# A change to a kernel

A Trainium2 kernel in raw Bass. Each change is traced through the code before it is run; then its result is given, and at the end why.

## The inputs

From the reference program:

~~~python
D_MODEL = 1024
BATCH = 1
SEQ = 256
DEPTH = 1
CONV_CH = 512
CONV_WIDTH = 31
N_HEADS = 8
HEAD_DIM = 64
ATTN_W = N_HEADS * HEAD_DIM
MOBA_BLOCK = 256
MOBA_TOPK = 3
Q_CHUNK = 128
N_EXPERTS = 32
TOP_K = 4
D_FF = D_MODEL
SWIGLU_LIMIT = 7.0
SWIGLU_ALPHA = 1.702
MOE_ROWS = 256
N_IN = 2 * CONV_CH + 3 * ATTN_W + 2 * D_MODEL
EPS = 1e-6
kernel_name = "hybrid_conformer_moba_moe_block"
_drawn_inputs = setup_inputs
def setup_inputs(seed: int = 0) -> dict:
    key = jax.random.key(seed)
    ks = jax.random.split(key, 20)
    L, D, C, A, E, F = DEPTH, D_MODEL, CONV_CH, ATTN_W, N_EXPERTS, D_FF
    n = jax.random.normal
    f32 = jnp.float32
    return {
        "x": n(ks[0], (BATCH, SEQ, D), f32),
        "norm1_g": 1.0 + 0.01 * n(ks[1], (L, D), f32),
        "w_in": n(ks[2], (L, D, N_IN), f32) * D ** -0.5,
        "b_gates": 0.01 * n(ks[3], (L, 2 * D), f32),
        "conv_dw": n(ks[4], (L, CONV_WIDTH, C), f32) * CONV_WIDTH ** -0.5,
        "conv_dw_b": 0.01 * n(ks[5], (L, C), f32),
        "conv_ln_g": 1.0 + 0.01 * n(ks[6], (L, C), f32),
        "conv_ln_b": 0.01 * n(ks[7], (L, C), f32),
        "w_conv_out": n(ks[8], (L, C, D), f32) * C ** -0.5,
        "q_norm_g": 1.0 + 0.01 * n(ks[9], (L, HEAD_DIM), f32),
        "k_norm_g": 1.0 + 0.01 * n(ks[10], (L, HEAD_DIM), f32),
        "w_attn_out": n(ks[11], (L, A, D), f32) * A ** -0.5,
        "w_out": n(ks[12], (L, D, D), f32) * D ** -0.5,
        "norm2_g": 1.0 + 0.01 * n(ks[13], (L, D), f32),
        "w_router": n(ks[14], (L, D, E), f32) * D ** -0.5,
        "b_router": 0.01 * n(ks[15], (L, E), f32),
        "w_up_gate": n(ks[16], (L, E, D, 2 * F), f32) * D ** -0.5,
        "b_up_gate": 0.01 * n(ks[17], (L, E, 2 * F), f32),
        "w_down": n(ks[18], (L, E, F, D), f32) * F ** -0.5,
        "b_down": 0.01 * n(ks[19], (L, E, D), f32),
    }
def setup_inputs(seed=0):
    import zlib
    import numpy as np
    out = dict(_drawn_inputs(seed))
    spreads = {}
    factors = {'norm1_g': 2.987,
     'b_gates': 8.0,
     'conv_dw_b': 8.72,
     'conv_ln_g': 68.217,
     'conv_ln_b': 76.35,
     'q_norm_g': 22.674,
     'k_norm_g': 8.0,
     'b_router': 10.332,
     'b_up_gate': 25.768,
     'b_down': 95.153,
     'norm2_g': 12.052}
    for name, (base, spread) in spreads.items():
        noise = np.random.default_rng([zlib.crc32(name.encode()), seed]).standard_normal(out[name].shape)
        drawn = base * np.exp(spread * noise) if base else spread * noise
        out[name] = __import__('jax').numpy.asarray(drawn.astype(out[name].dtype))
    for name, factor in factors.items():
        out[name] = (out[name] * factor).astype(out[name].dtype)
    return out
~~~

## The kernel

This version passes the check below. Parts that the changes do not touch are left out, as marked.

~~~python
import concourse.bass as bass
from concourse import mybir
from contextlib import ExitStack
F32 = mybir.dt.float32
F32R = mybir.dt.float32r
I32 = mybir.dt.int32
U32 = mybir.dt.uint32
ALU = mybir.AluOpType
ACT = mybir.ActivationFunctionType
AX = mybir.AxisListType
P = 128
T = 256
MT = T // P
D = 1024
KD = D // P
CC = 512
KC = CC // P
TAPS = 31
HEADS = 8
HD = 64
E = 32
TOPK = 4
FF = 1024
LIMIT = 7.0
ALPHA = 1.702
EPS = 1e-6
SLOTS = 32
REP = P // SLOTS
WIDE = 64
MAX_TILES = T // SLOTS
ITEMS = TOPK * T // SLOTS + E
T_FIRST, T_EXPERT, T_TILE, T_ORDER = 0, E + 1, E + 1 + ITEMS, E + 1 + 2 * ITEMS
TABLE = T_ORDER + E
WIDE_FIRST, WIDE_EVERY = 7, 4
GROUPS = 9
UPS = 2
DOWNS = 1
DOWNK = KD // DOWNS
UPK = KD // UPS
FAR = 1e30
def hybrid_block(nc, x, norm1_g, w_in, b_gates, conv_dw, conv_dw_b, conv_ln_g, conv_ln_b, w_conv_out,
# ... lines 42 to 44 left out
    with ctx:
        def sb(name, shape, dt=F32):
            return ctx.enter_context(nc.sbuf_tensor(name, shape, dt))
        def sem(name):
            return ctx.enter_context(nc.semaphore(name))
        def sb_placed(name, columns):
            t = sb(name, [P, columns])
            return t, nc.sbuf_base - 4 * columns
        UP_EVEN, EVEN_AT = sb_placed("up_even", KD * 2 * FF)
        UP_ODD, ODD_AT = sb_placed("up_odd", KD * 2 * FF)
        DOWN_EVEN, DOWN_AT = sb_placed("down_even", KD * D)
        DOWN_ODD, ODD_DOWN_AT = sb_placed("down_odd", KD * D)
        up = [r[:, :].rearrange("p (k n) -> p k n", k=KD) for r in (UP_EVEN, UP_ODD)]
        down = [r[:, :].rearrange("p (k n) -> p k n", k=KD) for r in (DOWN_EVEN, DOWN_ODD)]
        REG_U, REG_E = DOWN_ODD[:, 0:2048], DOWN_ODD[:, 4096:8192]
        E_AT = ODD_DOWN_AT + 4 * 4096
        REG_H = sb("reg_h", [P, 2048])
        REG_M = sb("reg_m", [P, 1280])
        REG_R = sb("reg_r", [P, 1152])
        slots = [REG_E, DOWN_EVEN[:, 0:4096], DOWN_EVEN[:, 4096:8192]]
        def part(name, at, column, n):
            return nc.alloc_sbuf_tensor_at(name, [P, n], F32R, offset=at + 4 * column)
        w_lo = [part("w_lo0", E_AT, 0, 4096), part("w_lo1", DOWN_AT, 0, 4096), part("w_lo2", DOWN_AT, 4096, 4096)]
        w_hi = [part("w_hi0", EVEN_AT, 0, 4096), part("w_hi1", EVEN_AT, 4096, 4096)]
        u_r = [part(n, EVEN_AT, 8192 + 2048 * i, 2048)[:, :].rearrange("p (k t) -> p k t", k=KD)
               for i, n in enumerate(("u_hi", "u_lo"))]
# ... lines 71 to 74 left out
        def tmp(at, n, **kw):
            v = UP_ODD[:, at:at + n]
            return v.rearrange("p (a b) -> p a b", **kw) if kw else v
# ... lines 78 to 95 left out
        mixT = uT
        u2T = uT
        def features(m):
            return hx[:, m, :].rearrange("t (f k) -> t k f", k=KD)
# ... lines 100 to 107 left out
        ACT_A, ACT_B, ACT_C = [REG_M[:, 256 * i:256 * i + 256] for i in range(3)]
        actT = REG_R[:, 896:1152].rearrange("p (r s) -> p r s", r=KD)
        XT = REG_R[:, 0:KD * SLOTS].rearrange("p (k s) -> p k s", k=KD)
# ... lines 111 to 114 left out
        gT = sb("gates_t", [2 * E, T])
        wr = REG_M[:, 0:KD * E].rearrange("p (k e) -> p k e", k=KD)
        ident = sb("ident", [P, P])
# ... lines 118 to 138 left out
        gate = sb("gate", [P, MT, E])
# ... lines 140 to 145 left out
        before = REG_M[0:E, 562:562 + E]
        at_turn = REG_M[0:E, 594:594 + E + 1]
        exp_col = REG_M[0:E, 630:630 + 3]
        by_turn = REG_M[0:E, 627:627 + 2]
        later = REG_M[0:E, 629:629 + 1]
        cum = sb("cum", [1, TABLE], I32)
# ... lines 152 to 155 left out
        bup = sb("bup", [P, 512])
        sel = sb("sel", [P, P])
# ... lines 158 to 161 left out
        qg, kg = par[:, 28:29], par[:, 29:30]
        bank = [ctx.enter_context(nc.psum_tensor(f"bank{i}", [P, 512], F32)) for i in range(8)]
        UP, ROWS, GA, YB = bank[0:4]
        def up_columns(a, k, q):
            return up[a][:, k, :].rearrange("p (g f) -> p g f", g=2)[:, :, 256 * q:256 * q + 256]
        S_BANKS, T_BANK, O_BANK = bank[4:6], bank[6], bank[7]
        PAR_BANK, RSTD_BANK = bank[4:6]
        acc = bank[4:8]
        def sems(names):
            return [sem(n) for n in names.split()]
        par_in, g1_in, small_in, bup_in, bdown_in, out_sem = sems("par_in g1_in small_in bup_in bdown_in out_sem")
# ... lines 173 to 181 left out
        bank_full = [sem(f"bank_full{i}") for i in range(4)]
        bank_free = [sem(f"bank_free{i}") for i in range(4)]
        ssx, rstd_ready, rstd_row, par_full, par_ready = sems("ssx rstd_ready rstd_row par_full par_ready")
        w_hi_ready, w_lo_ready, u_hi_ready, u_lo_ready = sems("w_hi_ready w_lo_ready u_hi_ready u_lo_ready")
        mix_hi, mix_lo, cv_hi, cv_lo, o_hi = sems("mix_hi mix_lo cv_hi cv_lo o_hi")
# ... lines 187 to 190 left out
        gates_ready, mix_ready, out_half = sems("gates_ready mix_ready out_half")
        std2, rstd2, v0_ready, expg, tab_ready = sems("std2 rstd2 v0_ready expg tab_ready")
        eqg_ready, gate_ready, wide_ready, cum_ready = sems("eqg_ready gate_ready wide_ready cum_ready")
        hot_built, rest_built, sel_ready, gathered, rows_turned = sems("hot_built rest_built sel_ready gathered rows_turned")
        xt_ready, scattered_left, scattered, hotT_full, hotT_ready = sems("xt_ready scattered_left scattered hotT_full hotT_ready")
        up_done = [sem(f"up_done{c}") for c in range(UPS)]
        down_done = [sem(f"down_done{c}") for c in range(DOWNS)]
# ... lines 198 to 204 left out
        ATT_W, CONV_W, OUT_W = GROUPS, GROUPS + 1, GROUPS + 2
# ... lines 206 to 210 left out
        for half in range(2):
            stream.append((wout[:, :, 512 * half:512 * half + 512],
                           slots[(OUT_W + half) % 3].rearrange("p (k n) -> p k n", k=KD)))
        def w_parts(i):
            k = stream[i][1].shape[1]
            return [t[:, :].rearrange("p (k n) -> p k n", k=k) for t in (w_hi[i % 2], w_lo[i % 3])]
        def half_of(i, w, b):
            if i >= OUT_W:
                return w[:, b * KD // 2:(b + 1) * KD // 2, :]
            n = w.shape[2] // 2
            return w[:, :, b * n:(b + 1) * n]
        def arrived(eng, i):
            eng.wait_ge(slot_in[i % 3], 16 * (i // 3 + (1 if i % 3 else 0)))
        U_XT = 0
        U_G = U_XT + 4
        def group_use(i, b):
            b += 2 * i
            return U_G + b + (b > 15) + (b > 16)
        U_MEAN, U_VAR = U_G + 16, U_G + 18
        U_ATT = U_G + 2 * GROUPS + 2
        U_CONV = U_ATT + 4
        U_OUT = U_CONV + 4
        U_U2T = U_OUT + 4
        U_LOG = U_U2T + 4
        U_TAB = U_LOG + 1
        U_WIDE = U_TAB + 2
        U_GT = U_TAB + 3
        U_KEYS = U_TAB + 4
        U_TURN = U_TAB + 6
        U_ENDS = U_TAB + 8
        U_ITEMS = U_TAB + 10
        SCORES = 2
        EXPS = SCORES + 1
        LAST_USE = [group_use(i, 1) for i in range(GROUPS)] + [U_ATT + 3, U_CONV + 3, U_OUT + 1, U_OUT + 3]
        def full(eng, u):
            eng.wait_ge(bank_full[u % 4], u // 4 + 1)
        def freed(eng, u):
            eng.wait_ge(bank_free[u % 4], u // 4 + 1)
        def used(eng, i):
            full(eng, LAST_USE[i])
        @block.sync
        def _(sp):
            for m in range(MT):
                sp.dma_start(hx[:, m, :], x[m * P:(m + 1) * P, :]).then_inc(x_in[m], 16)
            def up_part(a, c, n):
                return (UP_EVEN, UP_ODD)[a][:, n * c:n * c + n]
            def down_part(a, c, n):
                return (DOWN_EVEN, DOWN_ODD)[a][:, n * c:n * c + n]
            def load_up(a, c, e):
                n = 4 * FF
                sp.dma_start(up_part(a, c, n), w_up_gate[e, :, :].rearrange("(p k) n -> p (k n)", k=KD)[:, n * c:n * c + n]
                             ).then_inc(up_in[a][c // 2], 16)
            def load_up_row(a, k, e):
                n = 2 * FF
                sp.dma_start(up_part(a, k, n), w_up_gate[e, :, :].rearrange("(p k) n -> p (k n)", k=KD)[:, n * k:n * k + n]
                             ).then_inc(up_in[a][k // UPK], 16)
            def load_down(a, c, e):
                n = 2 * D
                sp.dma_start(down_part(a, c, n), w_down[e, :, :].rearrange("(p r) n -> p (r n)", r=KD)[:, n * c:n * c + n]
                             ).then_inc(down_in[a][0], 16)
            for i, (src, dst) in enumerate(stream):
# ... lines 272 to 283 left out
                if i == 5:
                    load_up(0, 3, 0)
                    for q in range(4):
                        sp.dma_start(bup[q * E:(q + 1) * E, :].rearrange("e (g f) -> e g f", g=2),
                                     b_up_gate.rearrange("e (g h f) -> e g h f", g=2, h=4)[:, :, q, :]).then_inc(bup_in, 16)
                if i == CONV_W:
                    sp.wait_ge(pv_done, HEADS)
# ... lines 291 to 312 left out
            load_down(1, 3, 1)
            full(sp, U_LOG)
            load_down(1, 0, 1)
            sp.wait_ge(cum_ready, 1)
            def expert_of(t):
                return sp.value_load(cum[0:1, bass.ds(t + T_ORDER, 1)], min_val=0, max_val=E - 1)
            def items_before(t):
                return sp.value_load(cum[0:1, bass.ds(t + T_FIRST, 1)], min_val=1, max_val=ITEMS - 1)
            def fetch_up(a, e, items):
                n = UPK * 2 * FF
                for c in range(UPS):
                    sp.wait_ge(up_done[c], items)
                    sp.dma_start(up_part(a, c, n), w_up_gate[bass.ds(e, 1), :, :].rearrange("e (p k) n -> p (e k n)", k=KD)[:, n * c:n * c + n]
                                 ).then_inc(up_in[a][c], 16)
            def fetch_up_sooner(a, e, items):
                n = UPK // 2 * 2 * FF
                for c in range(2 * UPS):
                    sp.wait_ge(*((up_quarter, items) if c == 0 else (up_done[c // 2], items)))
                    sp.dma_start(up_part(a, c, n), w_up_gate[bass.ds(e, 1), :, :].rearrange("e (p k) n -> p (e k n)", k=KD)[:, n * c:n * c + n]
                                 ).then_inc(up_in[a][c // 2], 16)
            def fetch_down(a, e, items):
                n = DOWNK * D
                for c in range(DOWNS):
                    sp.wait_ge(down_done[c], items)
                    sp.dma_start(down_part(a, c, n), w_down[bass.ds(e, 1), :, :].rearrange("e (p r) n -> p (e r n)", r=KD)[:, n * c:n * c + n]
                                 ).then_inc(down_in[a][c], 16)
            def fetch_last_down(a, e, items):
                n = 2 * D
                sp.wait_ge(down_done[DOWNS - 1], items)
                for c in range(4):
                    sp.dma_start(down_part(a, c, n), w_down[bass.ds(e, 1), :, :].rearrange("e (p r) n -> p (e r n)", r=KD)[:, n * c:n * c + n]
                                 ).then_inc(last_in[c], 16)
            def fetch(t, a, down, up=fetch_up):
                items = items_before(t - 1)
                e = expert_of(t)
                up(a, e, items)
                down(a, e, items)
            fetch(2, 0, fetch_down, fetch_up_sooner)
            fetch(3, 1, fetch_down)
            with sp.Fori(2, E // 2 - 1) as pair:
                for a in range(2):
# ... lines 354 to 401 left out
        def _(act):
            steps = [0]
            def step(ins):
                steps[0] += 1
                ins.then_inc(act_step, 1)
                act.wait_ge(act_step, steps[0])
# ... lines 408 to 422 left out
            def weights_high(i, b):
                if i == 0:
                    for c in range(4):
                        act.wait_ge(g0_in[c], 16)
                else:
                    arrived(act, i)
                nc.scalar.activation(half_of(i, w_parts(i)[0], b), half_of(i, stream[i][1], b), ACT.Identity).then_inc(w_hi_ready, 1)
# ... lines 430 to 463 left out
            def gate_bank(b, func):
                u = group_use(5, b)
                full(act, u)
                for c in range(2):
                    k = 2 * b + c
                    ins = nc.scalar.activation(gates[:, k, :], bank[u % 4][:, c * T:(c + 1) * T], func, bias=bgc[:, k:k + 1])
                ins.then_inc(bank_free[u % 4], 1)
# ... lines 471 to 522 left out
            for b in range(4):
                act.wait_ge(mix_ready, b + 1)
                if b == 0:
                    full(act, LAST_USE[GROUPS - 1])
                nc.scalar.activation(u_r[0][:, 2 * b:2 * b + 2, :], mixT[:, 2 * b:2 * b + 2, :], ACT.Identity).then_inc(mix_hi, 1)
            full(act, U_CONV + 3)
            for b in range(2):
# ... lines 530 to 535 left out
            for m in range(MT):
                freed(act, U_OUT + 2 + m)
                step(nc.scalar.activation(junk2[:, 512:1024], hx[:, m, 512:1024], ACT.Square, accum_out=st[:, 12 + m:13 + m]))
                nc.scalar.activation(st[:, 14 + m:15 + m], st[:, 12 + m:13 + m], ACT.Sqrt, bias=st[:, 20 + m:21 + m], scale=1.0 / D).then_inc(std2, 1)
            nc.scalar.activation(mx[:, 0, 0:1], epst[:], ACT.Exp)
            act.wait_ge(v0_ready, 1)
            for m in range(MT):
                ins = nc.scalar.activation(gt4[:, m, :], top[:, m, 0:TOPK], ACT.Exp, bias=st[:, 16 + m:17 + m],
                                           accum_out=st[:, 18 + m:19 + m])
            ins.then_inc(expg, 1)
            full(act, U_GT)
            nc.scalar.activation(gT[:], bank[U_GT % 4][0:2 * E, 0:T], ACT.Identity).then_inc(bank_free[U_GT % 4], 1)
            act.wait_ge(cum_ready, 1)
            for half in range(2):
                act.dma_start(bdown[half * E:(half + 1) * E, :], b_down[:, 512 * half:512 * half + 512]).then_inc(bdown_in, 16)
            items = act.value_load(cum[0:1, E:E + 1], min_val=1, max_val=ITEMS - 1)
            with act.Fori(0, items) as n:
# ... lines 553 to 557 left out
                for half in range(2):
                    r = slice(half * 64, half * 64 + 64)
                    nc.scalar.activation(ys[0:64, half, :], YB[r, :], ACT.Identity, scale=gslot[r, :]).then_inc(y_high, 1)
            for half, done in enumerate((scattered_left, scattered)):
                act.wait_ge(done, items + 1)
                nc.scalar.activation(outs[:, 0, 512 * half:512 * half + 512], acc[half][:], ACT.Identity).then_inc(out_first, 1)
                act.wait_ge(out_first, half + 1)
                act.dma_start(out[0:P, 512 * half:512 * half + 512], outs[:, 0, 512 * half:512 * half + 512]).then_inc(out_sem, 16)
        @block.vector
        def _(dve):
            steps = [0]
            def done(ins):
                steps[0] += 1
                ins.then_inc(dve_step, 1)
                return steps[0]
            def step(ins):
                dve.wait_ge(dve_step, done(ins))
            nc.vector.memset(ys[:].bitcast(F32), 0.0).then_inc(y_ready, 2)
            nc.vector.memset(hotT[:].bitcast(F32), 0.0).then_inc(hotT_ready, 1)
# ... lines 577 to 592 left out
            def weights_low(i, b):
                hi, lo = w_parts(i)
                dve.wait_ge(w_hi_ready, 2 * i + b)
                nc.vector.tensor_tensor(half_of(i, lo, b), half_of(i, stream[i][1], b), half_of(i, hi, b).bitcast(F32),
                                        ALU.subtract).then_inc(w_lo_ready, 1)
# ... lines 598 to 654 left out
            def attention_low(c):
                dve.wait_ge(o_hi, c + 1)
                nc.vector.tensor_tensor(ao_r[1][:, c, :], O_BANK[:, 0:T], ao_r[0][:, c, :].bitcast(F32), ALU.subtract).then_inc(o_read, 1)
# ... lines 658 to 685 left out
            nc.vector.scalar_tensor_tensor(xc, bank[U_MEAN % 4][:, 0:T].unsqueeze(1).to_broadcast([P, KC, T]), -1.0 / CC, cv,
                                           ALU.mult, ALU.add).then_inc(bank_free[U_MEAN % 4], 1)
            freed(dve, U_MEAN)
            nc.vector.tensor_tensor(sq, xc, xc, ALU.mult).then_inc(sqr_ready, 1)
# ... lines 690 to 699 left out
            def conv_half(t, b):
                return t[:, 2 * b:2 * b + 2, :]
# ... lines 702 to 705 left out
            for b in range(2):
                dve.wait_ge(cT_ready, b + 1)
                dve.wait_ge(cv_hi, b + 1)
                nc.vector.tensor_tensor(conv_half(cv_r[1], b), conv_half(cv, b), conv_half(cv_r[0], b).bitcast(F32), ALU.subtract).then_inc(cv_lo, 1)
            weights_low(CONV_W, 1)
            for b in range(4):
                u = U_ATT + b
                full(dve, u)
                freed(dve, LAST_USE[GROUPS - 1])
                nc.vector.tensor_tensor(mixT[:, 2 * b:2 * b + 2, :], bank[u % 4][:].rearrange("p (a b) -> p a b", a=2),
                                        gates[:, 8 + 2 * b:10 + 2 * b, :], ALU.mult).then_inc(bank_free[u % 4], 1)
            for b in range(2):
                weights_low(OUT_W, b)
            def mix_low(b):
                dve.wait_ge(mix_hi, b + 1)
                m = slice(2 * b, 2 * b + 2)
                nc.vector.tensor_tensor(u_r[1][:, m, :], mixT[:, m, :], u_r[0][:, m, :].bitcast(F32), ALU.subtract).then_inc(mix_lo, 1)
            for b in range(4):
                u = U_CONV + b
                full(dve, u)
                if b >= 1:
                    dve.wait_ge(mix_ready, b)
                nc.vector.tensor_tensor(prod, bank[u % 4][:].rearrange("p (a b) -> p a b", a=2),
                                        gates[:, 2 * b:2 * b + 2, :], ALU.mult).then_inc(bank_free[u % 4], 1)
                freed(dve, u)
                freed(dve, U_ATT + b)
                nc.vector.tensor_tensor(mixT[:, 2 * b:2 * b + 2, :], mixT[:, 2 * b:2 * b + 2, :], prod, ALU.add).then_inc(mix_ready, 1)
                if b >= 1:
                    mix_low(b - 1)
            mix_low(3)
            for b in range(2):
                weights_low(OUT_W + 1, b)
            def add_to_h(n, m):
                u = U_OUT + 2 * n + m
                full(dve, u)
                hs = hx[:, m, n * 512:(n + 1) * 512]
                nc.vector.tensor_tensor(hs, hs, bank[u % 4][:], ALU.add).then_inc(bank_free[u % 4], 1)
            for m in range(MT):
                add_to_h(0, m)
            for m in range(MT):
                add_to_h(1, m)
                for b in range(2):
                    u = U_U2T + 2 * m + b
                    full(dve, u)
                    nc.vector.tensor_tensor(u2T[:, 4 * b:4 * b + 4, m * P:(m + 1) * P],
                                            bank[u % 4][:].rearrange("p (a b) -> p a b", a=4),
                                            g2c[:, 4 * b:4 * b + 4].unsqueeze(2).to_broadcast([P, 4, P]),
                                            ALU.mult).then_inc(bank_free[u % 4], 1)
            dve.wait_ge(std2, MT)
            nc.vector.reciprocal(st[:, 6:8], st[:, 14:16]).then_inc(rstd2, 1)
            dve.wait_ge(rstd2, 1)
            def build_hot(slot, e):
                for m in range(MT):
                    nc.vector.tensor_scalar(hot[:, m, :], slot, pos[:, m, e], st[:, 6 + m:7 + m], ALU.is_equal, ALU.mult).then_inc(hot_built, 1)
            def build_rest(slot, e):
                for m in range(MT):
                    nc.vector.tensor_scalar(hotg[:, m, :].rearrange("p (r s) -> p r s", r=REP),
                                            slot.unsqueeze(1).to_broadcast([P, REP, SLOTS]),
                                            pos[:, m, e], None, ALU.is_equal).then_inc(rest_built, 1)
                    nc.vector.tensor_scalar(gcur[:, m:m + 1], gate[:, m, e], 1.0, None, ALU.mult).then_inc(rest_built, 1)
            def build_sel(e):
                nc.vector.tensor_scalar(sel[:], quarter_of[:], pick[:, e], None, ALU.mult).then_inc(sel_ready, 1)
# ... lines 768 to 803 left out
            slot_starts = iota[0:E, 0:T].rearrange("e (k s) -> e k s", s=SLOTS)[:, 1:MAX_TILES, 0]
            nc.vector.tensor_scalar(steps_over[:, 1:MAX_TILES], slot_starts, cn, None, ALU.is_lt).then_inc(bank_free[U_TAB % 4], 1)
            freed(dve, U_TAB)
            step(nc.vector.tensor_reduce(exp_col[:, 0:1], steps_over[:], AX.X, ALU.add))
# ... lines 808 to 811 left out
            step(nc.vector.tensor_scalar(key[:, 2:3], key[:, 1:2], key[:, 0:1], wide[:], ALU.subtract, ALU.mult))
            nc.vector.tensor_tensor(key[:, 3:4], key[:, 2:3], key[:, 0:1], ALU.add).then_inc(bank_free[U_WIDE % 4], 1)
            freed(dve, U_WIDE)
            def rows_turn(n, rows):
                dve.wait_ge(gathered, n + 1)
                nc.vector.transpose(XT, rows[:, 0:256].rearrange("p (f k) -> p k f", k=KD)).then_inc(rows_turned, 1)
            def rows_scale(n):
                dve.wait_ge(rows_turned, n + 1)
                nc.vector.tensor_tensor(XT, XT, g2c[:].unsqueeze(2).to_broadcast([P, KD, SLOTS]), ALU.mult).then_inc(xt_ready, 1)
# ... lines 821 to 823 left out
            step(nc.vector.tensor_reduce(turn[:], before[:], AX.X, ALU.add))
            nc.vector.tensor_scalar(at_turn[:], iota[0:E, 0:E + 1], turn[:], None, ALU.is_equal).then_inc(bank_free[U_KEYS % 4], 1)
            rows_scale(0)
            full(dve, U_TURN)
            nc.vector.tensor_copy(by_turn[:], bank[U_TURN % 4][0:E, 0:2]).then_inc(bank_free[U_TURN % 4], 1)
            full(dve, U_ENDS)
            nc.vector.tensor_scalar(past, iota[0:E, 0:ITEMS], bank[U_ENDS % 4][0:E, 0:1], None, ALU.is_ge).then_inc(bank_free[U_ENDS % 4], 1)
            full(dve, U_ITEMS)
            ib = bank[U_ITEMS % 4]
            done(nc.vector.tensor_copy(cum[0:1, T_FIRST:T_FIRST + E + 1], ib[0:1, 0:E + 1]))
            done(nc.vector.tensor_copy(cum[0:1, T_EXPERT:T_EXPERT + ITEMS], ib[0:1, 64:64 + ITEMS]))
            done(nc.vector.tensor_copy(cum[0:1, T_ORDER:T_ORDER + E], ib[0:1, 192:192 + E]))
            step(nc.vector.tensor_tensor(trow, iota[0:1, 0:ITEMS], ib[0:1, 128:128 + ITEMS], ALU.subtract))
            nc.vector.tensor_scalar(cum[0:1, T_TILE:T_TILE + ITEMS], trow, MAX_TILES - 1.0, None, ALU.min).then_inc(cum_ready, 1)
            def expert_of(n):
                return dve.value_load(cum[0:1, bass.ds(n + T_EXPERT, 1)], min_val=0, max_val=E - 1)
            def slot_of(n):
                j = dve.value_load(cum[0:1, bass.ds(n + T_TILE, 1)], min_val=0, max_val=MAX_TILES - 1)
                return iota[:, bass.ds(j * SLOTS, SLOTS)]
            dve.wait_ge(gate_ready, 1)
            dve.wait_ge(cum_ready, 1)
            items = dve.value_load(cum[0:1, E:E + 1], min_val=1, max_val=ITEMS - 1)
            with dve.Fori(0, items) as n:
# ... lines 847 to 851 left out
                dve.wait_ge(up_done[UPS - 1], n + 1)
                nc.vector.tensor_scalar(ACT_A, UP[:, 0:256], LIMIT, None, ALU.min).then_inc(clip_ready, 1)
                nc.vector.tensor_scalar(ACT_C, UP[:, 256:512], LIMIT, -LIMIT, ALU.min, ALU.max).then_inc(lin_ready, 1)
                dve.wait_ge(lin_ready, n + 1)
                dve.wait_ge(clip_ready, n + 1)
# ... lines 857 to 877 left out
        def _(pe):
            mm = nc.tensor.matmul
            def claim(u):
                if u >= 4:
                    freed(pe, u - 4)
            def product(o, lhs, rhs, n):
                for k in range(n):
                    ins = mm(o, lhs(k), rhs(k), start=(k == 0), stop=(k == n - 1))
                return ins
# ... lines 887 to 899 left out
            def product3(o, lhs, rhs, n, ks=None, before=None):
                for k in ks or range(n):
                    if before:
                        before(k)
                    for i, (a, b) in enumerate(((0, 0), (0, 1), (1, 0))):
                        ins = mm(o, lhs(a, k), rhs(b, k), start=(k == 0 and i == 0), stop=(k == n - 1 and i == 2))
                return ins
            def split(i, b):
                pe.wait_ge(w_lo_ready, 2 * i + b)
# ... lines 909 to 939 left out
            def token_group(i, base):
                w = w_parts(i)
                for b in range(2):
                    split(i, b)
                    for m in range(MT):
                        u = base + m
                        if b == 0:
                            claim(u)
                        ins = product3(bank[u % 4][:, b * T:(b + 1) * T], lambda a, k: u_r[a][:, k, m * P:(m + 1) * P],
                                       lambda a, k: w[a][:, k, b * T:(b + 1) * T], KD)
                        if b == 1:
                            ins.then_inc(bank_full[u % 4], 1)
            def out_product(i, m, first, end, before=None):
                w = w_parts(i)
                u = U_OUT + 2 * (i - OUT_W) + m
                if first == 0:
                    claim(u)
                ins = product3(bank[u % 4][:], lambda a, k: u_r[a][:, k, m * P:(m + 1) * P], lambda a, k: w[a][:, k, :], KD,
                               range(first, end), before)
                if end == KD:
                    ins.then_inc(bank_full[u % 4], 1)
                return ins
            for i in range(2, 5):
                token_group(i, U_G + 2 * i)
            def head(h):
                q0 = (h % 2) * HD
                return slice(q0, q0 + HD), h // 2
            def scores(h):
                r, c = head(h)
                if h < 2:
                    pe.wait_ge(qkT_ready, 4)
                else:
                    pe.wait_ge(s_read, h - 1)
                s = S_BANKS[h % 2]
                mm(s[:, 0:P], qT[r, c, 0:P], kT[r, c, 0:P], start=True, stop=True)
                mm(s[:, P:3 * P], qT[r, c, P:T], kT[r, c, :], start=True, stop=True).then_inc(s_full, 1)
            def transposed_probs(h):
                pe.wait_ge(p_scaled, 2 * h + 2)
                if h >= 1:
                    pe.wait_ge(t_read, h)
                for j in range(3):
                    ins = nc.tensor.transpose(T_BANK[:, j * P:(j + 1) * P], sc[h % 3][:, j * P:(j + 1) * P], ident[:])
                ins.then_inc(t_full, 1)
            def attend(h):
                r, c = head(h)
                pe.wait_ge(t_read, h + 1)
                if h % 2 == 0 and h >= 2:
                    pe.wait_ge(o_read, h // 2)
                p = pT[h % 2]
                v = [vv[:, m, h * HD:(h + 1) * HD] for m in range(MT)]
                mm(O_BANK[r, 0:P], v[0], p[:, 0, :], start=True, stop=True)
                mm(O_BANK[r, P:T], v[0], p[:, 1, :], start=True, stop=False)
                mm(O_BANK[r, P:T], v[1], p[:, 2, :], start=False, stop=True).then_inc(pv_done, 1)
            def qk_transposes():
                pe.wait_ge(qk_scaled, 2)
                for j in range(4):
                    i, m = divmod(j, 2)
                    for c in range(KC):
                        ins = nc.tensor.transpose(bank[4 + j][:, c * P:(c + 1) * P], (qn, kn)[i][:, m, c * P:(c + 1) * P], ident[:])
                    ins.then_inc(qkT_full, 1)
# ... lines 1000 to 1024 left out
            def branch(i, base, src, b, before=None):
                if b % 2 == 0:
                    split(i, b // 2)
                w = w_parts(i)
                u = base + b
                claim(u)
                for c in range(2):
                    ch = 2 * b + c
                    ins = product3(bank[u % 4][:, c * T:(c + 1) * T], lambda a, k: w[a][:, k, ch * P:(ch + 1) * P],
                                   lambda a, k: src[a][:, k, :], KC, before=before if c == 0 else None)
                ins.then_inc(bank_full[u % 4], 1)
            pe.wait_ge(o_read, KC)
            for b in range(4):
                branch(ATT_W, U_ATT, ao_r, b)
            for b in range(4):
                branch(CONV_W, U_CONV, cv_r, b, (lambda k: pe.wait_ge(cv_lo, k // 2 + 1)) if b == 0 else None)
            for b in range(2):
                split(OUT_W, b)
                for m in range(MT):
                    out_product(OUT_W, m, KD // 2 * b, KD // 2 * (b + 1), (lambda k: pe.wait_ge(mix_lo, k // 2 + 1)) if m == 0 else None)
            def transpose_h(m):
                freed(pe, U_OUT + m)
                freed(pe, U_OUT + 2 + m)
                for b in range(2):
                    u = U_U2T + 2 * m + b
                    claim(u)
                    for j in range(4):
                        k = 4 * b + j
                        ins = nc.tensor.transpose(bank[u % 4][:, j * P:(j + 1) * P], features(m)[:, k, :], ident[:])
                    ins.then_inc(bank_full[u % 4], 1)
            def logits(m):
                for b in range(2):
                    freed(pe, U_U2T + 2 * m + b)
                return product(bank[U_LOG % 4][:, m * E:(m + 1) * E], lambda k: u2T[:, k, m * P:(m + 1) * P], lambda k: wr[:, k, :], KD)
            split(OUT_W + 1, 0)
            out_product(OUT_W + 1, 0, 0, 4)
            out_product(OUT_W + 1, 1, 0, 4).then_inc(out_half, 1)
            split(OUT_W + 1, 1)
            out_product(OUT_W + 1, 0, 4, 8)
            out_product(OUT_W + 1, 1, 4, 6)
            transpose_h(0)
            out_product(OUT_W + 1, 1, 6, 8)
            pe.wait_ge(small_in, 32)
            claim(U_LOG)
            logits(0)
            transpose_h(1)
            def seed(j):
                return mm(acc[j][:], ident[:], hx[:, j // 2, j % 2 * 512:(j % 2 + 1) * 512], start=True, stop=False, skip_group_check=True)
            seed(0)
            logits(1).then_inc(bank_full[U_LOG % 4], 1)
            seed(1)
            seed(2)
            seed(3)
            def gather(o):
                for m in range(MT):
                    for q in range(REP):
                        ins = mm(o[q * SLOTS:(q + 1) * SLOTS, 0:256], hot[:, m, :], hx[:, m, 256 * q:256 * q + 256],
                                 start=(m == 0), stop=(m == MT - 1))
                ins.then_inc(gathered, 1)
# ... lines 1084 to 1089 left out
            mm(tb[0:E, 2 * E:2 * E + 1], msk[:, 0, :], ones[:, 0:1], start=True, stop=False)
            mm(tb[0:E, 2 * E:2 * E + 1], msk[:, 1, :], ones[:, 0:1], start=False, stop=True).then_inc(bank_full[U_TAB % 4], 1)
            pe.wait_ge(wide_ready, 1)
            claim(U_WIDE)
            mm(bank[U_WIDE % 4][0:E, 0:1], tri[0:E, 0:E], wide[:], start=True, stop=True).then_inc(bank_full[U_WIDE % 4], 1)
            pe.wait_ge(hot_built, MT)
            gather(GA)
            freed(pe, U_WIDE)
            claim(U_KEYS)
            mm(bank[U_KEYS % 4][0:E, 0:E], key[:, 3:4].to_broadcast([E, E]), ident[0:E, 0:E], start=True, stop=True).then_inc(bank_full[U_KEYS % 4], 1)
            pe.wait_ge(gate_ready, 1)
            claim(U_GT)
            for m in range(MT):
                for half in range(2):
                    ins = mm(bank[U_GT % 4][half * E:(half + 1) * E, m * P:(m + 1) * P], gate[:, m, :], ident[:], start=True, stop=True)
            ins.then_inc(bank_full[U_GT % 4], 1)
            freed(pe, U_KEYS)
            claim(U_TURN)
            o = bank[U_TURN % 4]
            mm(o[0:E, 0:1], at_turn[:, 0:E], exp_col[:, 0:1], start=True, stop=True)
            mm(o[0:E, 1:2], at_turn[:, 0:E], exp_col[:, 2:3], start=True, stop=False)
            mm(o[0:E, 1:2], at_turn[:, 1:E + 1], exp_col[:, 1:2], start=False, stop=True).then_inc(bank_full[U_TURN % 4], 1)
            def bias(n):
                pe.wait_ge(sel_ready, n + 1)
                mm(UP[:], sel[:], bup[:], start=True, stop=False, skip_group_check=True)
            freed(pe, U_GT)
            pe.wait_ge(bup_in, 64)
            bias(0)
            freed(pe, U_TURN)
            claim(U_ENDS)
            tiles, jump = by_turn[:, 0:1], by_turn[:, 1:2]
            mm(bank[U_ENDS % 4][0:E, 0:1], tri[0:E, 0:E], tiles, start=True, stop=False)
            mm(bank[U_ENDS % 4][0:E, 0:1], ident[0:E, 0:E], tiles, start=False, stop=True).then_inc(bank_full[U_ENDS % 4], 1)
            claim(U_ITEMS)
            ib = bank[U_ITEMS % 4]
            mm(ib[0:1, 0:E + 1], tiles, tri[0:E, 0:E + 1], start=True, stop=True)
            mm(ib[0:1, 192:192 + E], exp_col[:, 1:2], at_turn[:, 0:E], start=True, stop=True)
            freed(pe, U_ENDS)
            mm(ib[0:1, 64:64 + ITEMS], jump, past, start=True, stop=True)
            mm(ib[0:1, 128:128 + ITEMS], tiles, past, start=True, stop=True).then_inc(bank_full[U_ITEMS % 4], 1)
            def scatter(n):
                for half, done in enumerate((scattered_left, scattered)):
                    pe.wait_ge(y_ready, 2 * n + 1 + half)
                    for m in range(MT):
                        ins = mm(acc[2 * m + half][:], hotT[:, m, :], ys[:, half, :], start=False, stop=False, skip_group_check=True)
                    ins.then_inc(done, 1)
            def up_landed(a, c, pair, first):
                if a == 1:
                    return 16 * pair + 32
                if first:
                    return 48 if c == 0 else 32
                return 16 * pair + (64 if c == 0 else 48)
            def tile(n, a, pair, first=False, last=False):
                pe.wait_ge(xt_ready, n + 1)
                for k in range(KD):
                    if k % UPK == 0:
                        pe.wait_ge(up_in[a][k // UPK], up_landed(a, k // UPK, pair, first))
                    for q in range(REP):
                        ins = mm(UP[q * SLOTS:(q + 1) * SLOTS, :], XT[:, k, :], up_columns(a, k, q),
# ... lines 1149 to 1158 left out
                mm(GA[:, T:T + 1], hotg[:, 0, :], gcur[:, 0:1], start=True, stop=False)
                mm(GA[:, T:T + 1], hotg[:, 1, :], gcur[:, 1:2], start=False, stop=True).then_inc(hotT_full, 1)
                pe.wait_ge(hot_built, MT * n + 2 * MT)
                gather(ROWS)
                pe.wait_ge(clip_ready, n + 1)
                pe.wait_ge(lin_ready, n + 1)
                bias(n + 1)
# ... lines 1166 to 1175 left out
                ins.then_inc(down_done[DOWNS - 1], 1)
            def tiles_of(e, a, pair, last=False):
                first = pe.value_load(cum[0:1, bass.ds(e, 1)], min_val=0, max_val=ITEMS - 1)
                end = pe.value_load(cum[0:1, bass.ds(e + 1, 1)], min_val=1, max_val=ITEMS - 1)
                with pe.Fori(first, end) as n:
                    tile(n, a, pair, last=last)
            end = pe.alloc_register("first_end")
            with pe.Fori(0, end) as n:
                tile(n, 0, 0, first=True)
                pe.wait_ge(cum_ready, 1)
                pe.reg_load(end, cum[0:1, 1:2])
            tiles_of(1, 1, 0)
# ... lines 1188 to 1200 left out
_INS = ["x", "norm1_g", "w_in", "b_gates", "conv_dw", "conv_dw_b", "conv_ln_g", "conv_ln_b", "w_conv_out",
        "q_norm_g", "k_norm_g", "w_attn_out", "w_out", "norm2_g", "w_router", "b_router",
        "w_up_gate", "b_up_gate", "w_down", "b_down"]
def kernel(**inputs):
# ... lines 1205 to 1209 left out
    for name in _INS:
# ... lines 1211 to 1213 left out
        args.append(nc.dram_tensor("in_" + name, a.shape, mybir.dt.from_np(a.dtype), kind="ExternalInput").ap())
    result = nc.dram_tensor("out_0", (T, D), F32, kind="ExternalOutput").ap()
# ... lines 1216 to 1219 left out
~~~

## The check

Each version is built for the chip and then run in the instruction-level simulator with its race detector on. The run must end, and the outputs must be finite and agree with the reference within bounds. A version can fail by a data race, a semaphore race, a deadlock, NaN or inf, wrong values, a read of memory that it has not written, or a refusal by the build. The simulator fills memory that was never written with NaN and refuses most reads of bytes that still belong to an earlier tile.

## Change 1, to the kernel above

~~~diff
--- before.py
+++ after.py
@@ -30,7 +30,8 @@
 MAX_TILES = T // SLOTS
 ITEMS = TOPK * T // SLOTS + E
 T_FIRST, T_EXPERT, T_TILE, T_ORDER = 0, E + 1, E + 1 + ITEMS, E + 1 + 2 * ITEMS
-TABLE = T_ORDER + E
+T_LEAD = T_ORDER + E
+TABLE = T_LEAD + 1
 WIDE_FIRST, WIDE_EVERY = 7, 4
 GROUPS = 9
 UPS = 2
@@ -162,6 +163,7 @@
         qg, kg = par[:, 28:29], par[:, 29:30]
         bank = [ctx.enter_context(nc.psum_tensor(f"bank{i}", [P, 512], F32)) for i in range(8)]
         UP, ROWS, GA, YB = bank[0:4]
+        GT = ROWS[2 * E:4 * E, T:2 * T]
         def up_columns(a, k, q):
             return up[a][:, k, :].rearrange("p (g f) -> p g f", g=2)[:, :, 256 * q:256 * q + 256]
         S_BANKS, T_BANK, O_BANK = bank[4:6], bank[6], bank[7]
@@ -191,6 +193,7 @@
         gates_ready, mix_ready, out_half = sems("gates_ready mix_ready out_half")
         std2, rstd2, v0_ready, expg, tab_ready = sems("std2 rstd2 v0_ready expg tab_ready")
         eqg_ready, gate_ready, wide_ready, cum_ready = sems("eqg_ready gate_ready wide_ready cum_ready")
+        gt_full, gt_copied, turn_copied, lead_ready, order_ready = sems("gt_full gt_copied turn_copied lead_ready order_ready")
         hot_built, rest_built, sel_ready, gathered, rows_turned = sems("hot_built rest_built sel_ready gathered rows_turned")
         xt_ready, scattered_left, scattered, hotT_full, hotT_ready = sems("xt_ready scattered_left scattered hotT_full hotT_ready")
         up_done = [sem(f"up_done{c}") for c in range(UPS)]
@@ -234,7 +237,6 @@
         U_LOG = U_U2T + 4
         U_TAB = U_LOG + 1
         U_WIDE = U_TAB + 2
-        U_GT = U_TAB + 3
         U_KEYS = U_TAB + 4
         U_TURN = U_TAB + 6
         U_ENDS = U_TAB + 8
@@ -313,7 +315,6 @@
             load_down(1, 3, 1)
             full(sp, U_LOG)
             load_down(1, 0, 1)
-            sp.wait_ge(cum_ready, 1)
             def expert_of(t):
                 return sp.value_load(cum[0:1, bass.ds(t + T_ORDER, 1)], min_val=0, max_val=E - 1)
             def items_before(t):
@@ -347,7 +348,13 @@
                 e = expert_of(t)
                 up(a, e, items)
                 down(a, e, items)
-            fetch(2, 0, fetch_down, fetch_up_sooner)
+            sp.wait_ge(lead_ready, 1)
+            lead = sp.value_load(cum[0:1, T_LEAD:T_LEAD + 1], min_val=1, max_val=ITEMS - 1)
+            sp.wait_ge(order_ready, 1)
+            third = expert_of(2)
+            fetch_up_sooner(0, third, lead)
+            fetch_down(0, third, lead)
+            sp.wait_ge(cum_ready, 1)
             fetch(3, 1, fetch_down)
             with sp.Fori(2, E // 2 - 1) as pair:
                 for a in range(2):
@@ -543,8 +550,8 @@
                 ins = nc.scalar.activation(gt4[:, m, :], top[:, m, 0:TOPK], ACT.Exp, bias=st[:, 16 + m:17 + m],
                                            accum_out=st[:, 18 + m:19 + m])
             ins.then_inc(expg, 1)
-            full(act, U_GT)
-            nc.scalar.activation(gT[:], bank[U_GT % 4][0:2 * E, 0:T], ACT.Identity).then_inc(bank_free[U_GT % 4], 1)
+            act.wait_ge(gt_full, 1)
+            nc.scalar.activation(gT[:], GT, ACT.Identity).then_inc(gt_copied, 1)
             act.wait_ge(cum_ready, 1)
             for half in range(2):
                 act.dma_start(bdown[half * E:(half + 1) * E, :], b_down[:, 512 * half:512 * half + 512]).then_inc(bdown_in, 16)
@@ -707,20 +714,15 @@
                 dve.wait_ge(cT_ready, b + 1)
                 dve.wait_ge(cv_hi, b + 1)
                 nc.vector.tensor_tensor(conv_half(cv_r[1], b), conv_half(cv, b), conv_half(cv_r[0], b).bitcast(F32), ALU.subtract).then_inc(cv_lo, 1)
-            weights_low(CONV_W, 1)
             for b in range(4):
                 u = U_ATT + b
                 full(dve, u)
                 freed(dve, LAST_USE[GROUPS - 1])
                 nc.vector.tensor_tensor(mixT[:, 2 * b:2 * b + 2, :], bank[u % 4][:].rearrange("p (a b) -> p a b", a=2),
                                         gates[:, 8 + 2 * b:10 + 2 * b, :], ALU.mult).then_inc(bank_free[u % 4], 1)
-            for b in range(2):
-                weights_low(OUT_W, b)
-            def mix_low(b):
-                dve.wait_ge(mix_hi, b + 1)
-                m = slice(2 * b, 2 * b + 2)
-                nc.vector.tensor_tensor(u_r[1][:, m, :], mixT[:, m, :], u_r[0][:, m, :].bitcast(F32), ALU.subtract).then_inc(mix_lo, 1)
-            for b in range(4):
+            weights_low(CONV_W, 1)
+            weights_low(OUT_W, 0)
+            def mix_add(b):
                 u = U_CONV + b
                 full(dve, u)
                 if b >= 1:
@@ -730,8 +732,18 @@
                 freed(dve, u)
                 freed(dve, U_ATT + b)
                 nc.vector.tensor_tensor(mixT[:, 2 * b:2 * b + 2, :], mixT[:, 2 * b:2 * b + 2, :], prod, ALU.add).then_inc(mix_ready, 1)
-                if b >= 1:
-                    mix_low(b - 1)
+            def mix_low(b):
+                dve.wait_ge(mix_hi, b + 1)
+                m = slice(2 * b, 2 * b + 2)
+                nc.vector.tensor_tensor(u_r[1][:, m, :], mixT[:, m, :], u_r[0][:, m, :].bitcast(F32), ALU.subtract).then_inc(mix_lo, 1)
+            mix_add(0)
+            mix_add(1)
+            mix_low(0)
+            mix_add(2)
+            mix_low(1)
+            weights_low(OUT_W, 1)
+            mix_add(3)
+            mix_low(2)
             mix_low(3)
             for b in range(2):
                 weights_low(OUT_W + 1, b)
@@ -824,15 +836,16 @@
             step(nc.vector.tensor_reduce(turn[:], before[:], AX.X, ALU.add))
             nc.vector.tensor_scalar(at_turn[:], iota[0:E, 0:E + 1], turn[:], None, ALU.is_equal).then_inc(bank_free[U_KEYS % 4], 1)
             rows_scale(0)
+            nc.vector.tensor_copy(cum[0:1, T_LEAD:T_LEAD + 1], exp_col[0:1, 0:1]).then_inc(lead_ready, 1)
             full(dve, U_TURN)
-            nc.vector.tensor_copy(by_turn[:], bank[U_TURN % 4][0:E, 0:2]).then_inc(bank_free[U_TURN % 4], 1)
+            nc.vector.tensor_copy(by_turn[:], bank[U_TURN % 4][0:E, 0:2]).then_inc(turn_copied, 1)
+            nc.vector.tensor_copy(cum[0:1, T_ORDER:T_ORDER + E], bank[U_TURN % 4][0:1, 64:64 + E]).then_inc(order_ready, 1)
             full(dve, U_ENDS)
             nc.vector.tensor_scalar(past, iota[0:E, 0:ITEMS], bank[U_ENDS % 4][0:E, 0:1], None, ALU.is_ge).then_inc(bank_free[U_ENDS % 4], 1)
             full(dve, U_ITEMS)
             ib = bank[U_ITEMS % 4]
             done(nc.vector.tensor_copy(cum[0:1, T_FIRST:T_FIRST + E + 1], ib[0:1, 0:E + 1]))
             done(nc.vector.tensor_copy(cum[0:1, T_EXPERT:T_EXPERT + ITEMS], ib[0:1, 64:64 + ITEMS]))
-            done(nc.vector.tensor_copy(cum[0:1, T_ORDER:T_ORDER + E], ib[0:1, 192:192 + E]))
             step(nc.vector.tensor_tensor(trow, iota[0:1, 0:ITEMS], ib[0:1, 128:128 + ITEMS], ALU.subtract))
             nc.vector.tensor_scalar(cum[0:1, T_TILE:T_TILE + ITEMS], trow, MAX_TILES - 1.0, None, ALU.min).then_inc(cum_ready, 1)
             def expert_of(n):
@@ -1052,10 +1065,12 @@
                         k = 4 * b + j
                         ins = nc.tensor.transpose(bank[u % 4][:, j * P:(j + 1) * P], features(m)[:, k, :], ident[:])
                     ins.then_inc(bank_full[u % 4], 1)
-            def logits(m):
-                for b in range(2):
-                    freed(pe, U_U2T + 2 * m + b)
-                return product(bank[U_LOG % 4][:, m * E:(m + 1) * E], lambda k: u2T[:, k, m * P:(m + 1) * P], lambda k: wr[:, k, :], KD)
+            def logits(m, b):
+                freed(pe, U_U2T + 2 * m + b)
+                for k in range(4 * b, 4 * b + 4):
+                    ins = mm(bank[U_LOG % 4][:, m * E:(m + 1) * E], u2T[:, k, m * P:(m + 1) * P], wr[:, k, :],
+                             start=(k == 0), stop=(k == KD - 1))
+                return ins
             split(OUT_W + 1, 0)
             out_product(OUT_W + 1, 0, 0, 4)
             out_product(OUT_W + 1, 1, 0, 4).then_inc(out_half, 1)
@@ -1066,15 +1081,15 @@
             out_product(OUT_W + 1, 1, 6, 8)
             pe.wait_ge(small_in, 32)
             claim(U_LOG)
-            logits(0)
+            logits(0, 0)
             transpose_h(1)
+            logits(0, 1)
+            logits(1, 0)
+            logits(1, 1).then_inc(bank_full[U_LOG % 4], 1)
             def seed(j):
                 return mm(acc[j][:], ident[:], hx[:, j // 2, j % 2 * 512:(j % 2 + 1) * 512], start=True, stop=False, skip_group_check=True)
-            seed(0)
-            logits(1).then_inc(bank_full[U_LOG % 4], 1)
-            seed(1)
-            seed(2)
-            seed(3)
+            for j in range(3):
+                seed(j)
             def gather(o):
                 for m in range(MT):
                     for q in range(REP):
@@ -1092,38 +1107,40 @@
             pe.wait_ge(wide_ready, 1)
             claim(U_WIDE)
             mm(bank[U_WIDE % 4][0:E, 0:1], tri[0:E, 0:E], wide[:], start=True, stop=True).then_inc(bank_full[U_WIDE % 4], 1)
+            seed(3)
             pe.wait_ge(hot_built, MT)
             gather(GA)
             freed(pe, U_WIDE)
             claim(U_KEYS)
             mm(bank[U_KEYS % 4][0:E, 0:E], key[:, 3:4].to_broadcast([E, E]), ident[0:E, 0:E], start=True, stop=True).then_inc(bank_full[U_KEYS % 4], 1)
-            pe.wait_ge(gate_ready, 1)
-            claim(U_GT)
-            for m in range(MT):
-                for half in range(2):
-                    ins = mm(bank[U_GT % 4][half * E:(half + 1) * E, m * P:(m + 1) * P], gate[:, m, :], ident[:], start=True, stop=True)
-            ins.then_inc(bank_full[U_GT % 4], 1)
+            def bias(n):
+                pe.wait_ge(sel_ready, n + 1)
+                mm(UP[:], sel[:], bup[:], start=True, stop=False, skip_group_check=True)
+            freed(pe, U_LOG)
+            pe.wait_ge(bup_in, 64)
+            bias(0)
             freed(pe, U_KEYS)
             claim(U_TURN)
             o = bank[U_TURN % 4]
             mm(o[0:E, 0:1], at_turn[:, 0:E], exp_col[:, 0:1], start=True, stop=True)
             mm(o[0:E, 1:2], at_turn[:, 0:E], exp_col[:, 2:3], start=True, stop=False)
-            mm(o[0:E, 1:2], at_turn[:, 1:E + 1], exp_col[:, 1:2], start=False, stop=True).then_inc(bank_full[U_TURN % 4], 1)
-            def bias(n):
-                pe.wait_ge(sel_ready, n + 1)
-                mm(UP[:], sel[:], bup[:], start=True, stop=False, skip_group_check=True)
-            freed(pe, U_GT)
-            pe.wait_ge(bup_in, 64)
-            bias(0)
-            freed(pe, U_TURN)
+            mm(o[0:E, 1:2], at_turn[:, 1:E + 1], exp_col[:, 1:2], start=False, stop=True)
+            mm(o[0:1, 64:64 + E], exp_col[:, 1:2], at_turn[:, 0:E], start=True, stop=True).then_inc(bank_full[U_TURN % 4], 1)
+            def gates_turned(m):
+                for half in range(2):
+                    ins = mm(GT[half * E:(half + 1) * E, m * P:(m + 1) * P], gate[:, m, :], ident[:], start=True, stop=True)
+                return ins
+            pe.wait_ge(gate_ready, 1)
+            gates_turned(0)
+            pe.wait_ge(turn_copied, 1)
             claim(U_ENDS)
             tiles, jump = by_turn[:, 0:1], by_turn[:, 1:2]
             mm(bank[U_ENDS % 4][0:E, 0:1], tri[0:E, 0:E], tiles, start=True, stop=False)
             mm(bank[U_ENDS % 4][0:E, 0:1], ident[0:E, 0:E], tiles, start=False, stop=True).then_inc(bank_full[U_ENDS % 4], 1)
-            claim(U_ITEMS)
+            gates_turned(1).then_inc(gt_full, 1)
+            pe.wait_ge(order_ready, 1)
             ib = bank[U_ITEMS % 4]
             mm(ib[0:1, 0:E + 1], tiles, tri[0:E, 0:E + 1], start=True, stop=True)
-            mm(ib[0:1, 192:192 + E], exp_col[:, 1:2], at_turn[:, 0:E], start=True, stop=True)
             freed(pe, U_ENDS)
             mm(ib[0:1, 64:64 + ITEMS], jump, past, start=True, stop=True)
             mm(ib[0:1, 128:128 + ITEMS], tiles, past, start=True, stop=True).then_inc(bank_full[U_ITEMS % 4], 1)
@@ -1159,6 +1176,8 @@
                 mm(GA[:, T:T + 1], hotg[:, 0, :], gcur[:, 0:1], start=True, stop=False)
                 mm(GA[:, T:T + 1], hotg[:, 1, :], gcur[:, 1:2], start=False, stop=True).then_inc(hotT_full, 1)
                 pe.wait_ge(hot_built, MT * n + 2 * MT)
+                if first:
+                    pe.wait_ge(gt_copied, 1)
                 gather(ROWS)
                 pe.wait_ge(clip_ready, n + 1)
                 pe.wait_ge(lin_ready, n + 1)
~~~

### Trace

1. The hunks, in order.
- `T_LEAD = T_ORDER + E`, `TABLE = T_LEAD + 1`: `cum` grows by one int32.
- `GT = ROWS[2 * E:4 * E, T:2 * T]`: bank 1, partitions 64–127, columns 256–511.
- Five new semaphores: `gt_full`, `gt_copied`, `turn_copied`, `lead_ready`, `order_ready`.
- `U_GT` removed; it was use 44, bank 0.
- SP: the `cum_ready` wait moves below the third expert's fetch, which now waits for `lead_ready` and `order_ready`.
- ACT: copies `GT` to `gT`, with `gt_full` and `gt_copied`.
- DVE: `weights_low` and mix order changed; a lead copy is added; the order copy moves to the TURN bank.
- PE: `logits` split by half; seeds moved; `bias(0)` earlier; the order matmul moves from ITEMS to TURN; gate transposes split around ENDS; `gt_copied` waited for in first tiles.

2. Table sizes. ITEMS = 4·256/32 + 32 = 64, so T_EXPERT = 33, T_TILE = 97, T_ORDER = 161, T_LEAD = 193, TABLE = 194. Column 193 is inside `cum` and overlaps no other section. Growth is 4 bytes on one tensor.

3. Bank uses. U_ATT = 24, U_CONV = 28, U_OUT = 32, U_U2T = 36, U_LOG = 40, U_TAB = 41, U_WIDE = 43, U_KEYS = 45, U_TURN = 47, U_ENDS = 49, U_ITEMS = 51. Bank 0 loses its 12th full and free; does a printed wait still ask for 12? The old ones were `full(act, U_GT)` and `freed(pe, U_GT)`, both replaced. `bias(0)` now follows `freed(pe, U_LOG)`, `bank_free[0] >= 11`, which is what `claim(U_GT)` waited for. No count is orphaned in the printed code.

4. Bank 3. The TURN copy no longer increments `bank_free[3]`, which stays at 11. `claim(U_TURN)` needs `freed(43)`, 11: met. `claim(U_ITEMS)` would have needed 12, and it is removed together with `freed(pe, U_TURN)`. Their places are taken by `pe.wait_ge(turn_copied, 1)`, before `tiles` is read, and `pe.wait_ge(order_ready, 1)`, before ITEMS overwrites bank 3. DVE's `by_turn` copy precedes the order copy, so both reads are over at `order_ready`. `bank_full[3]` still reaches 12 at TURN and 13 at ITEMS, matching `full(dve, ...)`.

5. Bank 1. `claim(U_ENDS)` needs 12, which DVE's `at_turn` instruction supplies. `full(dve, U_ENDS)` needs `bank_full[1]` 13: KEYS gives 12, ENDS 13. `freed(pe, U_ENDS)` needs 13, given by the `past` instruction. The counts agree.

6. Is the order matmul legal in TURN? `mm(o[0:1, 64:64 + E], exp_col[:, 1:2], at_turn[:, 0:E], start=True, stop=True)` contracts 32 partitions into [1, 32], as before. Its start clears the written bits of bank 3, quadrant 0, but the groups in columns 0 and 1 have finished by then and their data remains. DVE copies `[0:1, 64:96]` into int32 as it did from column 192. The same values arrive.

7. Gate transposes. `GT[half*E:(half+1)*E, m*P:(m+1)*P]` starts at partitions 64 and 96, each 32 wide, column tiles that `gather` also uses. The Trainium skill's PSUM page makes the zero region one bank by the quadrants written, so these starts clear only quadrants 2 and 3. ENDS accumulates in quadrant 0 and is complete before `gates_turned(1)`.

8. Can `gates_turned(1)` collide with DVE's read of ENDS? `bank_full[1]` = 13 releases DVE to read `bank[1][0:32, 0:1]` while PE writes bank 1, partitions 64–127. The PSUM page states that engines in different quadrants of one bank may access it at once, and measures that as clean. ACT's `GT` read is in quadrants 2 and 3 as well, away from DVE's quadrant 0. Bytes and quadrants are both disjoint.

9. Earlier readers of bank 1. The TAB table may have used partitions 64–127; its filling is partly left out between the printed lines. PE passes `claim(U_KEYS)`, `bank_free[1] >= 11`, before any GT write, and that increment is on the last printed TAB reader.

10. Next writer of GT's quadrants: `gather(ROWS)`, in every quadrant. In the first tile it follows `pe.wait_ge(gt_copied, 1)`. The first loop is always entered, and it loads its real `end` at the bottom. Part of `tile` is left out before that wait; the printed neighbour there writes GA. Later PE readers of `gT` are covered by the same wait. The ACT copy goes from partitions 64–127 to 0–63, the shift that `ys[0:64, half, :]` from `YB[64:128]` already uses.

11. Does `bias(0)` deadlock by moving above TURN? It needs `sel_ready >= 1`. DVE's printed code from `step(... turn ...)` to `full(dve, U_ENDS)` contains no `build_sel`, and the old PE needed it before ENDS, so it lies earlier, in the part left out. The most that part can need of PE is KEYS, which PE issues before `bias(0)`. No cycle results. `sel` and `bup` are both waited for, and nothing else writes bank 0 before the first tile.

12. `gate_ready` is now waited for after TURN. PE only does more work beforehand. ACT, between `expg` and `gt_full`, issues nothing that TURN needs.

13. Is `lead` the right number? The old value was `cum[1]`, the tiles of turn 0. Experts 0 and 1 are preloaded statically (`load_up(0, 3, 0)`, `load_down(1, 3, 1)`), so turn 0 is expert 0. `tiles` is `exp_col[:, 0:1]` permuted by `at_turn`, so `cum[1]` equals `exp_col[0, 0]`. That column is written by a `step(...)`, whose wait precedes the copy.

14. SP order. `lead` is read after `lead_ready`, `expert_of(2)` after `order_ready`. SP then waits for `up_quarter` and `down_done` to reach `lead` before it passes `cum_ready`. Those need PE tiles, which need `cum_ready` from DVE, which does not wait for this SP fetch. `fetch(3, ...)` reads `cum[2]` after `cum_ready`. Other readers of the order section are ordered too, since ITEMS, and hence `cum_ready`, follows `order_ready` through PE.

15. DVE mix order. `w_lo_ready` still rises in the order CONV 1, OUT 0, OUT 1. The four ATT products need only ATT weights, made earlier. `mix_add(0)` and `(1)` need CONV branches 0 and 1, with half 0; `mix_add(2)` needs half 1, already issued. `mix_low(0)` needs `mix_hi` 1, which needs `mix_ready` 1. `weights_low(OUT_W, 1)` comes before `mix_add(3)`; PE needs it only at `split(OUT_W, 1)`. `prod` is reused after `mix_ready >= b`, and `mix_lo` rises in order 0 to 3. SP waits on these semaphores are partly left out.

16. Logits. `logits(m, b)` takes k = 4b…4b+3, exactly the `u2T` slice freed by U_U2T + 2m + b. `transpose_h(1)` sits inside the m = 0 group but writes uses 38 and 39, banks 2 and 3; the group is in bank 0. `logits(1, 0)` starts after group 0 stops, so its bit clearing loses nothing.

17. Seeds. Each now comes after `transpose_h(1)`, which waited for all of `hx`. `seed(3)` precedes every `scatter`. Banks 4–7 have no later printed user in between.

18. Weighing. No certain fault emerges. The riskiest new access is GT sharing bank 1 with ENDS and `gather(ROWS)`; the partition range 64–127 and `pe.wait_ge(gt_copied, 1)` close it. What remains is in lines left out, mainly in `tile` and SP's load waits. The forecast is that the version passes.

Verdict before the run: it passes the check (chance of passing: 86 in 100).

### Result

The version passed the check.

## Why change 1 passed

A near version failed with a data race:

~~~text
PsumBankConflict: PSUM bank conflict (core 0): DVE READ(bank1) and the earlier PE WRITE(bank1) both use PSUM bank 1, partitions 0-31, and nothing orders them: the earlier instruction is PE instruction #1292 and engine DVE is only synchronized with PE instructions through #1291.
Prior Instruction I-2989 :  PE Matmult out=[dt.float32@bank1_set+384:[[512, 32], [1, 128]]] in=[dt.float32@ident_set:[[128, 128], [1, 128]], dt.float32@gate_set+32:[[64, 128], [1, 32]]] start_tensor_calc=True stop_tensor_calc=True tile_size=(128, 32) tile_position=(0, 0) 
[cut]
~~~

From that version to this one:

~~~diff
--- before.py
+++ after.py
@@ -164,5 +164,5 @@
         bank = [ctx.enter_context(nc.psum_tensor(f"bank{i}", [P, 512], F32)) for i in range(8)]
         UP, ROWS, GA, YB = bank[0:4]
-        GT = ROWS[0:2 * E, T:2 * T]
+        GT = ROWS[2 * E:4 * E, T:2 * T]
         def up_columns(a, k, q):
             return up[a][:, k, :].rearrange("p (g f) -> p g f", g=2)[:, :, 256 * q:256 * q + 256]
@@ -1177,4 +1177,6 @@
                 mm(GA[:, T:T + 1], hotg[:, 1, :], gcur[:, 1:2], start=False, stop=True).then_inc(hotT_full, 1)
                 pe.wait_ge(hot_built, MT * n + 2 * MT)
+                if first:
+                    pe.wait_ge(gt_copied, 1)
                 gather(ROWS)
                 pe.wait_ge(clip_ready, n + 1)
~~~

The easiest place to break is bank 1. The gate transposes moved there, split around ENDS. After the second ENDS matmul raises `bank_full[1]` to 13, PE issues `gates_turned(1)` while DVE may be reading `bank[U_ENDS % 4][0:E, 0:1]`, partitions 0–31. No semaphore orders that pair.

The line that keeps it right is `GT = ROWS[2 * E:4 * E, T:2 * T]`, partitions 64–127. The deciding rule, from the Trainium skill's PSUM page and matched by the message, is that two engines must be ordered within one bank and 32-partition quadrant; different quadrants may be accessed together.

The near version had `GT = ROWS[0:2 * E, T:2 * T]`. Its message names a PE write at bank1+384, 32 partitions, from `gate_set+32`: column 256 + 128, so m = 1, half 0 of `gates_turned(1)`. DVE was synchronized through #1291 and the write was #1292, which fits the ENDS increment on the matmul just before. The DVE instruction is cut off, so the `past` read is the likely partner. The columns are disjoint; for this pair only the quadrant differs between the versions. The other hunk, the `gt_copied` wait before `gather(ROWS)`, comes later in PE's order and does not order the pair.

In the kernel before the change, the transposes went to bank 0 through `claim(U_GT)`, away from ENDS. What the near version would do on a chip was not run; the page measures such pairs as `PSUM_COLLISION`.

The trace in hindsight. Step 8 decided it: it set DVE's ENDS read against `gates_turned(1)` and separated them by quadrant, the very pair the near version's message points to. Step 17 is loose in "which waited for all of `hx`": `transpose_h(1)` opens with waits for U_OUT + 1 and U_OUT + 3, the m = 1 rows, and its claim of use 38 adds U_OUT + 2; the m = 0 rows had already been waited for by the earlier `transpose_h(0)`. Its conclusion about the seeds stands. Steps 9, 11, 13 and 15 lean on left-out lines: the TAB filling, the place of `build_sel`, the turn order and the SP waits. Step 10's "always entered" guesses how the loop reads its register. The pass settles these doubts for the simulator only.

To carry over. When a matmul result moves into a PSUM bank that another engine may be reading with no wait between, compare 32-partition quadrants, not columns: disjoint columns of one quadrant still conflict.
